# A change to a kernel

A Trainium2 kernel in raw Bass. Each change is traced through the code before it is run; then its result is given, and at the end why.

## The inputs

From the reference program:

~~~python
D_MODEL = 1024
BATCH = 1
SEQ = 1024
DEPTH = 1
DEC_BATCH = 1
DEC_SEQ = 2048
PAST_LEN = 128
D_MIX = D_MODEL
SSD_WIDTH = D_MIX // 2
SSD_HEADDIM = 64
SSD_HEADS = SSD_WIDTH // SSD_HEADDIM
SSD_GROUPS = 2
SSD_STATE = 128
SSD_CONV = 5
SSD_CHUNK = 128
SSD_CONV_CH = SSD_WIDTH + 2 * SSD_GROUPS * SSD_STATE
S5_WIDTH = D_MIX - SSD_WIDTH
S5_GROUP_CH = 16
S5_GROUPS = S5_WIDTH // S5_GROUP_CH
S5_STATE = 64
S5_MIN_DECAY = 1e-4
IN_COLS = SSD_WIDTH + SSD_CONV_CH + 2 * SSD_HEADS + S5_WIDTH
N_EXPERTS = 16
N_EXPERT_GROUPS = 4
EXPERTS_PER_GROUP = N_EXPERTS // N_EXPERT_GROUPS
TOP_K = 2
D_EXPERT = D_MODEL // 2
MOE_BLOCK = 128
DEEPNORM_ALPHA = (2 * DEPTH) ** 0.25
DEEPNORM_BETA = (8 * DEPTH) ** -0.25
LN_EPS = 1e-5
RMS_EPS = 1e-5
kernel_name = 'hymba_ssd_s5_deepnorm_moe_encoder'
~~~

The reference program's inputs, by name, type and shape:

~~~text
x_prompt: float32 [1, 1024, 1024]
x_sample: float32 [1, 2048, 1024]
c_prompt: float32 [1, 1024]
c_sample: float32 [1, 1024]
w_ada: float32 [1, 1024, 6144]
b_ada: float32 [1, 6144]
w_in: float32 [1, 1024, 2064]
conv_w: float32 [1, 5, 1024]
conv_b: float32 [1, 1024]
ssd_a_log: float32 [1, 2, 8]
ssd_dt_bias: float32 [1, 2, 8]
ssd_d: float32 [1, 8]
ssd_norm_w: float32 [1, 512]
s5_lam_re: float32 [1, 2, 32, 64]
s5_lam_im: float32 [1, 2, 32, 64]
s5_log_step: float32 [1, 2, 32]
s5_b_re: float32 [1, 32, 64, 16]
s5_b_im: float32 [1, 32, 64, 16]
s5_c_re: float32 [1, 2, 32, 16, 64]
s5_c_im: float32 [1, 2, 32, 16, 64]
s5_d: float32 [1, 512]
s5_w_glu: float32 [1, 512, 512]
s5_b_glu: float32 [1, 512]
w_out: float32 [1, 1024, 1024]
ln1_g: float32 [1, 1024]
ln1_b: float32 [1, 1024]
ln2_g: float32 [1, 1024]
ln2_b: float32 [1, 1024]
w_router: float32 [1024, 16]
b_router: float32 [16]
w_gate: float32 [1, 16, 1024, 512]
w_up: float32 [1, 16, 1024, 512]
w_down: float32 [1, 16, 512, 1024]
~~~

## The kernel

This version passes the check below. Parts that the changes do not touch are left out, as marked.

~~~python
from contextlib import ExitStack
import numpy as np
import concourse.bass as bass
from concourse import mybir
F32 = mybir.dt.float32
I32 = mybir.dt.int32
ALU = mybir.AluOpType
ACT = mybir.ActivationFunctionType
AX = mybir.AxisListType
P = 128
D = 1024
SAMPLE, PROMPT = 2048, 1024
TOK = SAMPLE + PROMPT
KT = D // P
WIDE = 512
NWIDE = TOK // WIDE
WIDE_SAMPLE = SAMPLE // WIDE
TPW = WIDE // P
NT = TOK // P
NT_SAMPLE = SAMPLE // P
EPS = 1e-5
ALPHA = 2.0 ** 0.25
SSD = 512
HEADS, HD = 8, 64
STATE = 128
CONV_CH, TAPS = 1024, 5
CT = CONV_CH // P
HALO = TAPS // 2
# ... lines 29 to 31 left out
PAIRS = G5 // 2
T5 = 16
C_S, C_P = SAMPLE // T5, PROMPT // T5
C_ALL = C_S + C_P
HALF = T5 * CH5 // P
SPK = T5 // HALF
NE, NG, EPG, DE = 16, 4, 4, 512
STREAMS, BLK = 2, 64
# ... lines 40 to 42 left out
class Semaphores:
# ... lines 44 to 46 left out
    def __call__(self, name, pool_dma=False):
        if self.free and not pool_dma:
            s = self.free.pop()
        else:
            s = self.ctx.enter_context(self.nc.semaphore(f"count{self.made}_{name}"))
# ... lines 52 to 63 left out
class Steps:
    def __init__(self, eng, sem, turn=None, per_turn=0, before=0):
        self.eng, self.sem, self.turn, self.per_turn, self.n, self.before = eng, sem, turn, per_turn, 0, before
    def done(self, ins):
        ins.then_inc(self.sem, 1)
        self.n += 1
    def wait(self, back=0):
        at = self.before + self.n - back
        self.eng.wait_ge(self.sem, at if self.turn is None else self.turn * self.per_turn + at)
    def then(self, ins):
        self.done(ins)
        self.wait()
    def end_turn(self):
        assert self.n == self.per_turn, (self.n, self.per_turn)
def seq_of(turn, turns_of_sample):
    return turn // turns_of_sample
def constants(C, pool, made):
    steps = Steps(pool, made)
    steps.done(pool.memset(C.ident[:], 0.0))
    for t in (C.le, C.ge, C.gt, C.lt, C.ones):
        steps.done(pool.memset(t[:], 1.0))
    steps.done(pool.memset(C.minus_half[:], -0.5))
    steps.wait()
    for t, sign, op, fill in ((C.ident, 1, ALU.not_equal, 1.0), (C.le, 1, ALU.is_ge, 0.0), (C.ge, -1, ALU.is_ge, 0.0),
                              (C.gt, -1, ALU.is_gt, 0.0), (C.lt, 1, ALU.is_gt, 0.0)):
# ... lines 89 to 101 stand in the diff
        ct, cs = sb("ct", [P, 2, KT]), sb("cs", [P, KT, 2])
        wt = sb("wt", [P, BUFS, KS, N])
        rows, bias = sb("rows", [2, N]), sb("bias", [2, N])
        c_in, b_in, act_c, mm, kept, added, out = (S(n) for n in ("c_in", "b_in", "act_c", "mm", "kept", "added", "out"))
        w_in = [S(f"w_in{j}") for j in range(BUFS)]
        with nc.Block() as block:
            @block.sync
            def _(sp):
                def load(n):
                    sp.dma_start(wt[:, n % BUFS], w[:, n * KS:(n + 1) * KS, lo:hi]).then_inc(w_in[n % BUFS], 16)
                sp.dma_start(ct[:], c_all.rearrange("s (p k) -> p s k", p=P)).then_inc(c_in, 16)
                for n in range(BUFS):
                    load(n)
                for s in range(2):
                    sp.dma_start(bias[s:s + 1, :], b_ada[:, lo:hi]).then_inc(b_in, 16)
                for n in range(BUFS, PIECES):
                    sp.wait_ge(mm, n - BUFS + 1)
                    load(n)
                sp.wait_ge(added, 1)
                sp.dma_start(mod[:, lo:hi], rows[:]).then_inc(out, 16)
# ... lines 122 to 130 stand in the diff
                act.activation(cs[:], ct[:].rearrange("p s k -> p k s"), ACT.Silu).then_inc(act_c, 1)
                act.wait_ge(mm, PIECES)
                for b in range(BANKS):
                    act.activation(rows[:, b * WIDE:(b + 1) * WIDE], C.bank[b][0:2, :], ACT.Copy).then_inc(kept, 1)
            @block.tensor
            def _(pe):
                pe.wait_ge(act_c, 1)
                for n in range(PIECES):
                    pe.wait_ge(w_in[n % BUFS], n // BUFS * 16 + 16)
                    for i in range(KS):
                        k = n * KS + i
                        for b in range(BANKS):
                            mul = pe.matmul(C.bank[b][0:2, :], cs[:, k, :], wt[:, n % BUFS, i, b * WIDE:(b + 1) * WIDE], start=k == 0, stop=k == KT - 1)
# ... lines 144 to 150 stand in the diff
    OUTS = CT + 2 * TPW
    RING = 4
    XB = SSD // P + 2
    UNITS = TPW * XB // 4
    START, END = {0, WIDE_SAMPLE}, {WIDE_SAMPLE - 1, NWIDE - 1}
    LAST = NWIDE - 1
    ADA, DT32 = 4, 32
    x, conv_w, conv_b = A["x"], A["conv_w"], A["conv_b"]
    w_ada, w_in_dram = A["w_ada"][0].rearrange("(p k) n -> p k n", p=P), A["w_in"][0].rearrange("(p k) n -> p k n", p=P)
    W_PARTS = ((XBC0, XBC0 + SSD), (XBC0 + SSD, DT0 + DT32), (Z0, Z0 + SSD), (DT0 + DT32, IN_COLS))
    with ExitStack() as ctx:
        sb = lambda n, s: ctx.enter_context(nc.sbuf_tensor("pro_" + n, s, F32))
# ... lines 163 to 171 left out
        rows = sb("rows", [P, TPW * XB * P])
        part, pick = sb("part", [P, WIDE]), sb("pick", [P, 2 * HEADS])
        turned, ring, dt_bank, dt_turned = C.bank[0:2], C.bank[2:2 + RING], C.bank[6], C.bank[7]
# ... lines 175 to 178 left out
        ada_rows, ada_bank, mod_bank = rows[:, 0:WIDE], C.bank[2], C.bank[3]
# ... lines 180 to 200 left out
        with nc.Block() as block:
            @block.sync
            def _(sp):
# ... lines 204 to 211 left out
                def store_rows(m):
                    sp.wait_ge(unit_kept, (m + 1) * UNITS)
                    sp.dma_start(xb[m * WIDE:(m + 1) * WIDE, :].rearrange("(a p) n -> p a n", p=P),
                                 rows[:].rearrange("p (a n) -> p a n", a=TPW)).then_inc(rows_stored, 16)
                def load_ada(k):
                    sp.dma_start(ada_w[:, k % ADA], w_ada[:, k, 0:2 * D]).then_inc(ada_here[k % ADA], 16)
# ... lines 218 to 224 left out
                for q, (lo, hi) in enumerate(W_PARTS):
                    sp.dma_start(w[:, :, lo:hi], w_in_dram[:, :, lo:hi]).then_inc(w_in_here[q], 16)
# ... lines 227 to 252 left out
            def _(dve):
# ... lines 254 to 263 left out
                def right_edge(m, c):
                    at = raw[:, c, HALO + WIDE:2 * HALO + WIDE]
# ... lines 266 to 270 left out
                def convolve(m, channels):
# ... lines 272 to 274 left out
                    for k in range(TAPS):
                        for i, c in enumerate(channels):
# ... lines 277 to 281 left out
                            else:
                                chain.wait(back=len(channels) - 1 - (i if k == TAPS - 1 else 0))
# ... lines 284 to 289 left out
                def left_edge(m, c):
                    at = raw[:, c, 0:HALO]
                    dve.wait_ge(convolved, (m - 1) * CT + c + 1)
                    if m in START:
                        dve.memset(at, 0.0).then_inc(edged, 1)
                    else:
                        dve.tensor_copy(at, raw[:, c, WIDE:WIDE + HALO]).then_inc(edged, 1)
# ... lines 297 to 325 left out
            def _(pe):
# ... lines 327 to 379 left out
                for m in range(NWIDE):
                    j = m % 2
                    pe.wait_ge(h_ready, (m + 1) * KT)
                    for o in range(OUTS):
# ... lines 384 to 388 left out
                        for k in range(KT):
                            if o < CO:
                                left, right = w[:, k, XBC0 + o * P:XBC0 + (o + 1) * P], ht[:, j, k, :]
                            else:
                                a = (o - CO) % TPW
                                at = Z0 if o < CO + TPW else U0
# ... lines 395 to 469 left out
def back_and_states(nc, C, S, dt_bias, a_log, xb, u, turned_dram, hb_dram):
    H2 = 2 * HEADS
    BOTH = 2 * T5 * CH5
    QUARTERS, RING = 4, 4
    OWN = SSD // QUARTERS
    PER = PAIRS // QUARTERS
    PRE = 6
    with ExitStack() as ctx:
        sb = lambda n, s: ctx.enter_context(nc.sbuf_tensor("bas_" + n, s, F32))
        bias, alog, decay = sb("bias", [P, H2]), sb("alog", [P, H2]), sb("decay", [P, H2])
        v, w_dt, to_end = (sb(n, [P, NT, H2]) for n in ("v", "w_dt", "to_end"))
        rows, xw = sb("rows", [P, 2, SSD + 2 * STATE]), sb("xw", [P, 2, SSD])
# ... lines 482 to 487 left out
        t1, t2 = sb("t1", [P, 2, T5 * CH5]), sb("t2", [P, 2, T5 * CH5])
        ub, wb, sums, back_y = C.bank[0:2], C.bank[2:4], C.bank[4:6], C.bank[6:8]
        decay_sums = [C.bank[5 + n // 2][:, n % 2 * NT * HEADS:(n % 2 + 1) * NT * HEADS].rearrange("p (c h) -> p c h", h=HEADS) for n in range(6)]
        here, soft, expd, summed, decayed = (S(n) for n in ("here", "soft", "expd", "summed", "decayed"))
        weighted, states, held_ready, carried, zeroed, zero_stored = (
            S(n) for n in ("weighted", "states", "held_ready", "carried", "zeroed", "zero_stored"))
        picked_s, picked_p, dve_made, turned, ut_ready, turned_w, w_ready, added, read_out = (
# ... lines 495 to 497 left out
        wide = lambda t: t.unsqueeze(2).to_broadcast([P, HEADS, HD])
# ... lines 499 to 508 left out
        with nc.Block() as block:
            @block.sync
            def _(sp):
# ... lines 512 to 518 left out
                def load_rows(i):
                    if i >= 2:
                        sp.wait_ge(states, i - 1)
                    c = chunk_of(i)
                    sp.dma_start(rows[:, i % 2, :], xb[c * P:(c + 1) * P, :]).then_inc(rows_here[i % 2], 16)
# ... lines 524 to 528 left out
                def chunk(i, j):
                    if i + 2 < NT:
                        load_rows(i + 2)
                    sp.wait_ge(carried, i + 1)
                    sp.dma_start(hb_dram[slot_of(chunk_of(i))], hb[:, i % RING, :]).then_inc(hb_stored[i % RING], 16)
                sp.dma_start(bias[:], dt_bias.to_broadcast([P, H2])).then_inc(here, 16)
                sp.dma_start(alog[:], a_log.to_broadcast([P, H2])).then_inc(here, 16)
# ... lines 536 to 543 left out
                for j in range(2):
                    sp.wait_ge(stored[j], 16 * PAIRS // 2)
# ... lines 546 to 549 left out
            def _(pool):
                def pair(m, j):
                    q = m // PER
                    pool.wait_ge(u_here[q % 2], q // 2 * 32 + 32)
                    if m >= 2:
                        pool.wait_ge(turned, m - 1)
                    for g in range(2):
                        at = (m % PER * 2 + g) * CH5
                        put = pool.tensor_copy(pp[:, j, g * T5 * CH5:(g + 1) * T5 * CH5].rearrange("p (t i) -> p t i", i=CH5)[:, ::-1],
                                               up[:, q % 2, :, at:at + CH5])
                    put.then_inc(picked_p, 1)
                def chunk(i, j):
# ... lines 562 to 565 left out
                    if i >= 2:
                        pool.wait_ge(states, i - 1)
                    pool.tensor_tensor(by_head(xw[:, j, :]), by_head(rows[:, j, 0:SSD]), wide(C.dt_to_end[:, c, bwd]), ALU.mult).then_inc(weighted, 1)
# ... lines 569 to 571 left out
            def _(dve):
# ... lines 573 to 575 left out
                dve.wait_ge(here, 32)
# ... lines 577 to 584 left out
                def prepare(m, j):
                    q = m // PER
                    dve.wait_ge(u_here[q % 2], q // 2 * 32 + 32)
                    if m >= 2:
                        dve.wait_ge(turned, m - 1)
                    for g in range(2):
                        at = (m % PER * 2 + g) * CH5
                        put = dve.tensor_copy(ps[:, j, g * T5 * CH5:(g + 1) * T5 * CH5].rearrange("p (t i) -> p t i", i=CH5)[:, ::-1],
                                              us[:, q % 2, :, at:at + CH5])
                    put.then_inc(picked_s, 1)
                    if m >= 2:
                        dve.wait_ge(turned_w, m - 1)
                    power = [C.power_w[c][:, m].unsqueeze(3).to_broadcast([P, 2, T5, CH5]) for c in range(2)]
# ... lines 598 to 610 left out
                def chunk(i, j):
                    c = chunk_of(i)
                    if not opens(i):
                        dve.wait_ge(carried, i)
                        dve.tensor_tensor(by_head(held[:]), by_head(hb[:, (i - 1) % RING, :]), wide(C.whole[:, c, bwd]), ALU.mult).then_inc(held_ready, 1)
                        dve.wait_ge(held_ready, i - sum(opens(n) for n in range(i)) + 1)
                    dve.wait_ge(states, i + 1)
                    if i >= RING:
                        dve.wait_ge(hb_stored[i % RING], i // RING * 16)
                    if opens(i):
                        dve.tensor_copy(hb[:, i % RING, :], back_y[j][:, :]).then_inc(carried, 1)
                    else:
                        dve.tensor_tensor(hb[:, i % RING, :], held[:], back_y[j][:, :], ALU.add).then_inc(carried, 1)
                in_order(pair, chunk)
            @block.scalar
            def _(act):
                steps = Steps(act, expd)
                act.wait_ge(here, 32)
                steps.done(act.activation(decay[:], alog[:], ACT.Exp))
                act.wait_ge(soft, 3)
                steps.then(act.activation(w_dt[:], w_dt[:], ACT.Exp))
                steps.then(act.activation(w_dt[:], w_dt[:], ACT.Ln, bias=1.0))
                for n, to in enumerate((C.from_start[:, :, fwd], to_end[:, :, fwd], C.whole[:, :, fwd],
                                        C.from_start[:, :, bwd], to_end[:, :, bwd], C.whole[:, :, bwd])):
                    act.wait_ge(summed, n // 2 * 2 + 2)
                    steps.done(act.activation(to, decay_sums[n], ACT.Exp))
                def read(m):
                    act.wait_ge(added, m + 1)
# ... lines 639 to 647 stand in the diff
                    if m >= 2:
                        act.wait_ge(stored[j], m // 2 * 16)
                        act.wait_ge(added, m - 1)
                    for s, (at, n) in enumerate(((0, C_S), (C_S, C_P))):
                        act.activation(ut[:, j, :, :, at:at + n].rearrange("p g k c -> p (g k) c"),
                                       ub[s][:, 0:4 * n].rearrange("p (a c) -> p a c", c=n), ACT.Copy).then_inc(ut_ready, 1)
                    if m:
                        read(m - 1)
                    act.wait_ge(turned_w, m + 1)
                    for r in range(2):
                        act.activation(w[:, j, r].rearrange("p k d n -> p (k d n)"), wb[r][:, :], ACT.Copy).then_inc(w_ready, 1)
                in_order(pair, lambda i, j: None)
                read(PAIRS - 1)
            @block.tensor
            def _(pe):
                def turn_u(m, j):
# ... lines 664 to 666 left out
                    for g in range(2):
                        for k in range(HALF):
                            n = g * HALF + k
                            pe.transpose(ub[0][:, n * C_S:(n + 1) * C_S], ps[:, j, n * P:(n + 1) * P], C.ident[0:C_S, 0:C_S])
                            tr = pe.transpose(ub[1][:, n * C_P:(n + 1) * C_P], pp[:, j, n * P:(n + 1) * P], C.ident[0:C_P, 0:C_P])
                    tr.then_inc(turned, 1)
# ... lines 673 to 700 left out
                def chunk(i, j):
# ... lines 702 to 704 left out
                    if i >= 2:
                        pe.wait_ge(carried, i - 1)
# ... lines 707 to 709 left out
                    mul.then_inc(states, 1)
# ... lines 711 to 716 left out
def scan_forward(nc, C, S, xb, bc, zs, hb_dram, d_skip, y_ssd):
    with ExitStack() as ctx:
        sb = lambda n, s: ctx.enter_context(nc.sbuf_tensor("fwd_" + n, s, F32))
        h_fore, hb = sb("h_fore", [P, 4, SSD]), sb("hb", [P, 2, SSD])
        rows, chan, z = sb("rows", [P, 2, SSD + 2 * STATE]), sb("chan", [P, 2, 4, P]), sb("z", [P, 2, SSD])
# ... lines 722 to 728 left out
        cb, seg, self_y, fore_y, back_y, states = (C.bank[0], C.bank[1:3], C.bank[3], C.bank[4], C.bank[5], C.bank[6:8])
# ... lines 730 to 733 left out
        weighted, mixed, off_read, carried, summed, normed = (
# ... lines 735 to 737 left out
        wide = lambda t, n: t.rearrange("p a h -> p (a h)").unsqueeze(2).to_broadcast([P, HEADS, n])
# ... lines 739 to 746 left out
        def chunks(eng, body, last=NT):
# ... lines 748 to 750 left out
        with nc.Block() as block:
            @block.sync
            def _(sp):
                def load(m, j, later=True):
# ... lines 755 to 757 left out
                    sp.dma_start(rows[:, j, :], xb[piece(m), :]).then_inc(rows_here[j], 16)
# ... lines 759 to 774 left out
            def _(pool):
                def prepare(m, j):
                    pool.wait_ge(seg_mm, m)
                    pool.nop(nofuse=True)
                    pool.tensor_tensor(sums_b[:], tri(C.ge), wide(C.adt[:, one(m), bwd], P), ALU.mult).then_inc(masked, 1)
# ... lines 780 to 784 left out
                    pool.tensor_tensor(by_head(xw[:, j, :]), by_head(rows[:, j, 0:SSD]),
                                       wide(C.dt_to_end[:, one(m), fwd], HD), ALU.mult).then_inc(xw_ready, 1)
                    pool.tensor_tensor(by_head(skip[:, j, :]), by_head(rows[:, j, 0:SSD]),
                                       d[:].unsqueeze(2).to_broadcast([P, HEADS, HD]), ALU.mult).then_inc(skipped, 1)
# ... lines 789 to 861 left out
            def _(act):
# ... lines 863 to 873 left out
                def weights(m):
                    act.wait_ge(weighted, m)
                    act.nop(nofuse=True)
                    for h in range(HEADS):
                        put = act.activation(weight_f[:, h, :], C.le[:], ACT.Copy, scale=flat(C.dt[:, one(m), h:h + 1]))
                    put.then_inc(weight_f_made, 1)
                    for h in range(HEADS):
                        put = act.activation(weight_b[:, h, :], C.ge[:], ACT.Copy, scale=flat(C.dt[:, one(m), HEADS + h:HEADS + h + 1]))
# ... lines 882 to 889 left out
                def sums_fore(m):
                    act.wait_ge(seg_mm, m)
                    act.nop(nofuse=True)
                    for h in range(HEADS):
                        put = act.activation(sums_f[:, h, :], C.le[:], ACT.Copy, scale=flat(C.adt[:, one(m), h:h + 1]))
# ... lines 895 to 919 left out
            def _(dve):
                def begin(m, j):
                    at = one(m)
# ... lines 923 to 981 left out
def s5_tables(C, S, room, lam_re, lam_im, log_step, b_re, b_im, d_skip):
    PD = PAIRS * 2
# ... lines 984 to 992 left out
    power = [view((T5 + 1) * PD).rearrange("p (n q) -> p n q", q=PD) for n in range(2)]
    t1, t2 = (view(8 * PD).rearrange("p (n q) -> p n q", q=PD) for n in range(2))
    u1, u2 = (view(PD * CH5).rearrange("p (a d i) -> p a d i", d=2, i=CH5) for n in range(2))
    d5 = view(SSD)[0:CH5, :]
    here, done, powers_spread = S("here"), S("done"), S("powers_spread")
    def load(sp):
        for to, a in ((lr, lam_re), (li, lam_im), (b[0], b_re), (b[1], b_im)):
            sp.dma_start(to[:], a).then_inc(here, 16)
        for g in range(2):
            sp.dma_start(ls[g * N5:(g + 1) * N5, :], log_step[g:g + 1, :].to_broadcast([N5, PD])).then_inc(here, 16)
        sp.dma_start(d5[:], d_skip.to_broadcast([CH5, SSD])).then_inc(here, 16)
    def compute(dve):
        steps = Steps(dve, done)
        ts = lambda o, a, s1, op0, s2=None, op1=ALU.bypass: steps.then(dve.tensor_scalar(o, a, s1, s2, op0, op1))
        tt = lambda o, a, c, op: steps.then(dve.tensor_tensor(o, a, c, op))
        stt = lambda o, a, s, c, op0, op1: steps.then(
            dve.scalar_tensor_tensor(out=o, in0=a, scalar=s, in1=c, op0=op0, op1=op1))
        A = {n: t[:] for n, t in v.items()}
# ... lines 1011 to 1027 left out
        dve.wait_ge(here, 16 * 7)
# ... lines 1029 to 1062 left out
        for of, out, by_k in ((A["x"], A["sin"], 0.0), (A["p"], A["cos"], 1.0)):
# ... lines 1064 to 1075 left out
        while n < T5:
            by = [power[c][:, n:n + 1, :].to_broadcast([P, n, PD]) for c in range(2)]
# ... lines 1078 to 1083 left out
        for c in range(2):
            steps.then(dve.tensor_copy(C.carry_re[:, c, :], power[0][:, T5, :]))
        C.powers_made = steps.n
        ts(C.carry_im[:, 0, :], power[1][:, T5, :], -1.0, ALU.mult)
        steps.then(dve.tensor_copy(C.carry_im[:, 1, :], power[1][:, T5, :]))
# ... lines 1089 to 1093 left out
        for out, op, (p, q) in (("fr", ALU.add, (("cos", lr), ("sin", li))), ("fi", ALU.subtract, (("sin", lr), ("cos", li)))):
# ... lines 1095 to 1098 left out
        f = [A[n].rearrange("p (a d) -> p a d", d=2).unsqueeze(3).to_broadcast([P, PAIRS, 2, CH5]) for n in ("fr", "fi")]
        bb = [t[:].unsqueeze(2).to_broadcast([P, PAIRS, 2, CH5]) for t in b]
        for out, op, (p, q) in ((0, ALU.subtract, ((0, 0), (1, 1))), (1, ALU.add, ((0, 1), (1, 0)))):
            tt(u1[:], f[p[0]], bb[p[1]], ALU.mult)
            tt(u2[:], f[q[0]], bb[q[1]], ALU.mult)
            tt(C.b_bar[:, :, out], u1[:], u2[:], op)
    def spread(pool):
        pool.wait_ge(done, C.powers_made)
        for c in range(2):
            w = power[c][:].rearrange("p q (a d) -> p a d q", d=2)
            pool.tensor_copy(C.power_w[c][:, :, 0, :], w[:, :, 0, 0:T5])
            pool.tensor_copy(C.power_w[c][:, :, 1, :], w[:, :, 1, T5 - 1::-1])
# ... lines 1111 to 1136 stand in the diff
    Q = T5 + 1
    TC = T5 * CH5
    LAGS = 2 * T5 - 1
    STORED_AT = (PAIRS // 2, PAIRS * 3 // 4, PAIRS)
    with ExitStack() as ctx:
        sb = lambda n, s: ctx.enter_context(nc.sbuf_tensor("out5_" + n, s, F32))
        c = [sb(f"c{n}", [P, PAIRS, 2, CH5]) for n in range(2)]
        e = sb("e", [P, BUFS, 2, 2, Q * CH5])
        t1, t2 = sb("t1", [P, 2, Q * CH5]), sb("t2", [P, 2, Q * CH5])
# ... lines 1146 to 1148 left out
        ut = sb("ut", [P, BUFS, 2, HALF, C_ALL])
        st = sb("st", [P, 2, 2, 2, C_ALL])
        ys, yp = sb("ys", [C_S, T5, SSD]), sb("yp", [C_P, T5, SSD])
# ... lines 1152 to 1156 left out
        with nc.Block() as block:
            @block.sync
            def _(sp):
                sp.dma_start(c[0][:], c_re).then_inc(c_here, 16)
                sp.dma_start(c[1][:], c_im).then_inc(c_here, 16)
                for m in range(PAIRS):
                    j, own = m % BUFS, m // BUFS * 16 + 16
# ... lines 1164 to 1168 left out
                    sp.wait_ge(lags_stored[j], own)
                    for g in range(2):
                        for k in range(HALF):
                            rows = bass.AP(tensor=kernels.tensor, offset=((j * 2 + g) * CH5 * LAGS * CH5) + k * SPK * CH5,
                                           ap=[[CH5, SPK], [LAGS * CH5, CH5], [1, TC]])
                            sp.dma_start(toe[:, j, g, k, :], rows).then_inc(toe_here[j], 16)
                sp.wait_ge(out, 32 * len(STORED_AT))
            @block.gpsimd
            def _(pool):
                def pick_b(m):
                    if m >= BUFS:
                        pool.wait_ge(kernel_mm, m - BUFS + 1)
                    pool.tensor_copy(bs[:, m % BUFS], C.b_bar[:, m].rearrange("p r d i -> p r d i")).then_inc(b_picked, 1)
                def enter(m):
                    j = m % 2
# ... lines 1184 to 1195 stand in the diff
                    pick_b(m)
                pool.wait_ge(zeroed, 1)
                for m in range(PAIRS):
                    enter(m)
                    if m + AHEAD < PAIRS:
                        pick_b(m + AHEAD)
            @block.vector
            def _(dve):
                steps, lag = Steps(dve, dve_made), Steps(dve, lag_steps)
                four = lambda x: x.rearrange("p d (q i) -> p d q i", i=CH5)
                def entering(m):
# ... lines 1207 to 1209 left out
                    power = [C.power_y[r][:, m].unsqueeze(3).to_broadcast([P, 2, Q, CH5]) for r in range(2)]
                    cc = [c[r][:, m].unsqueeze(2).to_broadcast([P, 2, Q, CH5]) for r in range(2)]
                    steps.done(dve.tensor_tensor(four(t1[:]), cc[0], power[0], ALU.mult))
                    steps.then(dve.tensor_tensor(four(t2[:]), cc[1], power[1], ALU.mult))
                    steps.then(dve.tensor_tensor(e[:, j, 0], t1[:], t2[:], ALU.subtract))
                    steps.done(dve.tensor_tensor(four(t1[:]), cc[0], power[1], ALU.mult))
                    steps.then(dve.tensor_tensor(four(t2[:]), cc[1], power[0], ALU.mult))
                    steps.then(dve.scalar_tensor_tensor(out=e[:, j, 1], in0=t1[:], scalar=-1.0, in1=t2[:], op0=ALU.mult, op1=ALU.subtract))
                def kernel_lags(m):
# ... lines 1219 to 1221 left out
                    to = lags[:, j]
# ... lines 1223 to 1228 left out
                    for g in range(2):
                        lag.wait(back=0)
# ... lines 1231 to 1280 left out
            def _(act):
                def store(first, last):
                    act.wait_ge(gelued, 4 * last)
# ... lines 1284 to 1297 left out
def load_across(eng, to, row, sem):
    eng.dma_start(to, row.to_broadcast([P, row.shape[-1]])).then_inc(sem, 16)
def mix_out(nc, C, S, y_ssd, yg, x, mod, W, v_dram, h_dram):
# ... lines 1301 to 1304 left out
    with ExitStack() as ctx:
        sb = lambda n, s: ctx.enter_context(nc.sbuf_tensor("mix_" + n, s, F32))
# ... lines 1307 to 1317 left out
        gate_here, wg_here, wo_here, wr_here, scale_here, norm_here, ya_here, yb_here, one_added, turned, taken, gated, mixed, mix_read, ln, rooted, h_made = (
# ... lines 1319 to 1325 left out
        with nc.Block() as block:
            @block.sync
            def _(sp):
                def load_y(m):
                    wide = bass.ds(m * WIDE, WIDE) if not isinstance(m, int) else slice(m * WIDE, (m + 1) * WIDE)
                    sp.dma_start(yb[:], yg[wide, :].rearrange("(a p) n -> p a n", p=P)).then_inc(yb_here, 16)
                    sp.dma_start(ya[:], y_ssd[wide, :].rearrange("(a p) n -> p a n", p=P)).then_inc(ya_here, 16)
                def load_x(m, j):
                    wide = bass.ds(m * WIDE, WIDE) if not isinstance(m, int) else slice(m * WIDE, (m + 1) * WIDE)
                    sp.dma_start(xt[:, j], x[wide, :].rearrange("(a p) n -> p a n", p=P)).then_inc(x_here[j], 16)
# ... lines 1336 to 1338 left out
                for s in range(2):
                    for kind, to, here in ((4, scale, scale_here), (2, g1, norm_here), (3, shift, norm_here)):
                        sp.dma_start(to[:, s, :], mod[s:s + 1, kind * D:(kind + 1) * D].to_broadcast([P, D])).then_inc(here, 16)
# ... lines 1342 to 1423 left out
            def in_order(turn_gate, products, turn_h, logits, summed):
                def wide(m, j, more=True, first=False):
                    for a in range(TPW):
                        of = (m, a - 2) if a >= 2 else None if first else (m - 1, a + 2)
                        products(m, j, a, 0)
                        if of:
                            logits(*of)
                        products(m, j, a, 1, range(0, KT // 2))
                        if of:
                            summed(*of)
                        products(m, j, a, 1, range(KT // 2, KT))
                        if a:
                            turn_h(m, a - 1)
                        elif not first:
                            turn_h(m - 1, TPW - 1)
                    if more:
                        turn_gate(m + 1, 1 - j)
                return wide
            @block.tensor
            def _(pe):
# ... lines 1444 to 1488 left out
                wide = in_order(turn_gate, products, turn_h, logits, summed)
# ... lines 1490 to 1505 left out
            def _(act):
# ... lines 1507 to 1520 left out
                def turn_h(m, a):
                    n, r = m * TPW + a, a % 2
                    rows = bass.ds(n * P, P) if not isinstance(n, int) else slice(n * P, (n + 1) * P)
# ... lines 1524 to 1569 left out
def route(nc, C, S, b_router, w_gate, w_up, w_down):
    with ExitStack() as ctx:
        sb = lambda n, s, dt=F32: ctx.enter_context(nc.sbuf_tensor("rou_" + n, s, dt))
# ... lines 1573 to 1575 left out
        top, top2, one = sb("top", [P, NT]), sb("top2", [P, NT]), sb("one", [P, NT])
        group, group_tie = sb("group", [P, NT, NG]), sb("group_tie", [P, NT, NG])
        down_i, down = sb("down_i", [P, NE], I32), sb("down", [P, NE])
        base, base_b = sb("base", [P, NT + 1, NE]), sb("base_b", [P, NT + 1, NE])
# ... lines 1580 to 1590 left out
        SLOTS = 2 * NT // 4
# ... lines 1592 to 1598 left out
        with nc.Block() as block:
# ... lines 1600 to 1620 left out
            def _(dve):
# ... lines 1622 to 1729 left out
                for s in range(STREAMS):
                    last = dve.tensor_copy(C.sink[:, s, :], real[s * BLK:(s + 1) * BLK, :])
# ... lines 1732 to 1760 left out
def last_norm(nc, S, ctx, half, v_dram, v_summed, ln_g_row, ln_b_row, out_sample, out_prompt):
    BUFS = 6
# ... lines 1763 to 1766 left out
    sb = lambda n, s: ctx.enter_context(nc.sbuf_tensor("las_" + n, s, F32))
# ... lines 1768 to 1771 left out
        S(n) for n in ("last_w_here", "totalled", "centre_found", "squared", "rooted", "centred", "shifted"))
# ... lines 1773 to 1776 left out
    def loads(sp):
        def store(n):
            to, at = (out_sample, n) if n < NT_SAMPLE else (out_prompt, n - NT_SAMPLE)
# ... lines 1780 to 1839 left out
def experts(nc, C, S, h_dram, mod, w_gate, w_up, w_down, v_dram, ln_g, ln_b, out_sample, out_prompt):
# ... lines 1841 to 1843 left out
    with ExitStack() as ctx:
        sb = lambda n, s, dt=F32: ctx.enter_context(nc.sbuf_tensor("exp_" + n, s, dt))
# ... lines 1846 to 1852 left out
        picked, turned, gate_mm, up_mm, down_mm, silu_done, hid_done, hid_turned, out0_read, out1_read = (
# ... lines 1854 to 1871 left out
        with nc.Block() as block:
            @block.sync
            def _(sp):
# ... lines 1875 to 1885 left out
                here = experts_of(1)
                load(1, wg, gv, wg_here, gate_mm, *here)
                load(1, wu, uv, wu_here, up_mm, *here)
                with sp.Fori(2, NBLK) as b:
                    last, here = experts_of(b - 1), experts_of(b)
# ... lines 1891 to 1899 left out
            def _(pool):
# ... lines 1901 to 1911 left out
                def add_rows(b, j, first=False):
# ... lines 1913 to 1919 left out
                    for s in range(STREAMS):
                        rows = slice(s * BLK, (s + 1) * BLK)
# ... lines 1922 to 1944 left out
            def _(pe):
                def hidden(b, j, of, bank, here, done, read):
                    for s in range(STREAMS):
                        pe.wait_ge(here[s], b * 16 + 16)
                    pe.wait_ge(read, b)
                    pe.wait_ge(turned, b + 1)
                    pe.nop(nofuse=True)
                    for k in range(KT):
                        for s in range(STREAMS):
                            rows = slice(s * BLK, (s + 1) * BLK)
                            mul = pe.matmul(bank[rows, :], ht[:, j, k, rows], of[:, s, k * DE:(k + 1) * DE], start=k == 0, stop=k == KT - 1)
                    mul.then_inc(done, 1)
                def down(b, j):
# ... lines 1958 to 1960 left out
                    for bank, read, q in ((out0, out0_read, 0), (out1, out1_read, 1)):
                        pe.wait_ge(read, b)
                        pe.nop(nofuse=True)
                        for k in range(KD):
                            for s in range(STREAMS):
                                rows = slice(s * BLK, (s + 1) * BLK)
# ... lines 1967 to 1977 left out
                def last():
# ... lines 1979 to 1983 left out
            def _(act):
# ... lines 1985 to 1988 left out
                def result(b, j):
                    act.wait_ge(out1_read, b)
                    act.nop(nofuse=True)
                    act.activation(scale[:], g2[:, 0, :], ACT.Copy, scale=C.row_gate[:, 0, one(b)]).then_inc(half_scale, 1)
# ... lines 1993 to 1998 left out
                def last():
# ... lines 2000 to 2006 left out
            def _(dve):
                def turn(b, j, reused=True):
# ... lines 2009 to 2012 left out
                    dve.transpose(ht[:, j].rearrange("p k (a q) -> p a k q", a=QUADS),
                                  h[:, j].rearrange("p a (i k) -> p a k i", k=KT)).then_inc(turned, 1)
# ... lines 2015 to 2050 left out
                def last():
# ... lines 2052 to 2056 left out
                blocks(dve, body, first, last)
# ... lines 2058 to 2061 left out
def encoder(nc, A, out_sample, out_prompt):
    def scratch(name, shape, dt=F32):
        return nc.dram_tensor(name, shape, dt, kind="Internal").ap()
    with ExitStack() as ctx:
        C = Kept()
        S = Semaphores(nc, ctx)
        kept = lambda name, shape, dt=F32: ctx.enter_context(nc.sbuf_tensor(name, shape, dt))
        C.ident, C.le, C.ge, C.gt, C.lt, C.ones = (kept(n, [P, P]) for n in ("ident", "le", "ge", "gt", "lt", "ones"))
        C.minus_half = kept("minus_half", [P, 1])
        C.bank = [ctx.enter_context(nc.psum_tensor(f"bank{b}", [P, WIDE], F32)) for b in range(8)]
        mod = scratch("mod", [2, 6 * D])
# ... lines 2073 to 2076 left out
        with ExitStack() as front:
            own = lambda n, s: front.enter_context(nc.sbuf_tensor(n, s, F32))
            C.power_y = [own(f"power_y{c}", [P, PAIRS, 2, T5 + 1]) for c in range(2)]
            C.power_w = [own(f"power_w{c}", [P, PAIRS, 2, T5]) for c in range(2)]
            C.carry_re, C.carry_im = own("carry_re", [P, 2, 2 * PAIRS]), own("carry_im", [P, 2, 2 * PAIRS])
            C.b_bar = own("b_bar", [P, PAIRS, 2, 2, CH5])
            C.d5_diag = own("d5_diag", [CH5, G5, CH5])
            C.dt_raw = own("dt_raw", [P, NT, 2 * HEADS])
# ... lines 2085 to 2091 stand in the diff
            with ExitStack() as of_dt:
                C.dt, C.adt, C.dt_to_end, C.from_start, C.whole = (
                    of_dt.enter_context(nc.sbuf_tensor(n, [P, NT, 2 * HEADS], F32)) for n in ("dt", "adt", "dt_to_end", "from_start", "whole"))
# ... lines 2095 to 2103 stand in the diff
        C.source, C.sink = kept("source", [P, QUADS, NBLK], I32), kept("sink", [BLK, STREAMS, NBLK], I32)
        C.row_gate = kept("row_gate", [P, 2, NBLK])
        v, h = scratch("v", [TOK + P, D]), scratch("h", [TOK, D])
        mix_out(nc, C, S, y_ssd, yg, A["x"], mod, A, v, h)
        C.route_ranked = 73
        C.wg, C.wu, C.wd = (kept(n, [P, 2, KT * DE]) for n in ("wg", "wu", "wd"))
        C.wg_here, C.wu_here, C.wd_here = ([ctx.enter_context(nc.semaphore(f"{n}_here{j}")) for j in range(2)] for n in ("wg", "wu", "wd"))
        route(nc, C, S, A["b_router"], A["w_gate"][0], A["w_up"][0], A["w_down"][0])
        experts(nc, C, S, h, mod, A["w_gate"][0], A["w_up"][0], A["w_down"][0], v, A["ln2_g"], A["ln2_b"], out_sample, out_prompt)
def layout(a):
# ... lines 2114 to 2126 left out
    by_state = lambda x: t(x.reshape(2, PAIRS, 2, N5).transpose(2, 3, 1, 0).reshape(P, 2 * PAIRS))
    a["s5_lam_re"], a["s5_lam_im"] = by_state(a["s5_lam_re"][0]), by_state(a["s5_lam_im"][0])
    a["s5_log_step"] = t(a["s5_log_step"][0].reshape(2, PAIRS, 2).transpose(2, 1, 0).reshape(2, 2 * PAIRS))
    for n in ("s5_b_re", "s5_b_im"):
        a[n] = t(a[n][0].reshape(PAIRS, 2, N5, CH5).transpose(1, 2, 0, 3).reshape(P, PAIRS, CH5))
# ... lines 2132 to 2147 left out
~~~

## The check

Each version is built for the chip and then run in the instruction-level simulator with its race detector on. The run must end, and the outputs must be finite and agree with the reference within bounds. A version can fail by a data race, a semaphore race, a deadlock, NaN or inf, wrong values, a read of memory that it has not written, or a refusal by the build. The simulator fills memory that was never written with NaN and refuses most reads of bytes that still belong to an earlier tile. The race detector takes semaphore waits and drains, with what follows from them, as order. Queue order serves between TensorE's matmuls and transposes, except in the row-tile case below; on another engine it does not order a compute instruction's write after an earlier compute instruction's read, whatever the distance. It also counts as data races, when nothing orders them, two engines on one PSUM bank and 32-partition quadrant, reads included; two matmuls from different row tiles of one tiling mode into one bank and quadrant; and two Pool instructions in which different Q7 cores both read or both write the same 16 partitions, the cores being counted from each operand's start partition. A wait on an engine's compute instruction covers its earlier compute instructions. Most reads of SBUF or PSUM bytes last written under another tensor's name are refused, padding included.

## Change 1, to the kernel above

~~~diff
--- before.py
+++ after.py
@@ -89,13 +89,13 @@
         steps.done(pool.affine_select(out=t[:], in_=t[:], compare_op=op, fill=fill, base=0, pattern=[[sign, P]],
                                       channel_multiplier=-sign))
     return steps.n
-def adapt(nc, C, S, c_all, w_ada, b_ada, mod, kinds, beside):
+def adapt(nc, C, S, c_all, w_ada, b_ada, mod, kinds, on_vector, pool_first, pool_last):
     lo, hi = kinds.start * D, kinds.stop * D
     N = hi - lo
     BANKS = N // WIDE
     KS = 2 * 2 * D // N
     PIECES = KT // KS
-    BUFS = 4
+    BUFS = 3
     w = w_ada.rearrange("(p k) n -> p k n", p=P)
     with ExitStack() as ctx:
         sb = lambda n, s: ctx.enter_context(nc.sbuf_tensor(f"ada{lo}_{n}", s, F32))
@@ -122,9 +122,11 @@
                 sp.wait_ge(out, 16)
             @block.gpsimd
             def _(pool):
+                pool_first(pool)
                 pool.wait_ge(b_in, 32)
                 pool.wait_ge(kept, BANKS)
                 pool.tensor_tensor(rows[:], rows[:], bias[:], ALU.add).then_inc(added, 1)
+                pool_last(pool)
             @block.scalar
             def _(act):
                 act.wait_ge(c_in, 16)
@@ -144,7 +146,7 @@
                     mul.then_inc(mm, 1)
             @block.vector
             def _(dve):
-                beside(dve)
+                on_vector(dve)
     S.clear()
 def project(nc, C, S, A, zs, u, xb, bc):
     CO = CT
@@ -639,9 +641,9 @@
                     for d in range(2):
                         way = slice(None, None, -1) if d else slice(None)
                         x = sums[d][:, 0:2 * C_ALL].rearrange("p (r c) -> p c r", r=2)
-                        to = C.states[:, :, :, :, m * 2 + d]
-                        act.activation(to[:, 0:C_S, :, 0], x[:, 0:C_S, :][:, way, :], ACT.Copy)
-                        put = act.activation(to[:, 0:C_P, :, 1], x[:, C_S:C_ALL, :][:, way, :], ACT.Copy)
+                        to = C.states[:, :, :, m * 2 + d]
+                        act.activation(to[:, 0:C_S, :], x[:, 0:C_S, :][:, way, :], ACT.Copy)
+                        put = act.activation(to[:, C_S:C_ALL, :], x[:, C_S:C_ALL, :][:, way, :], ACT.Copy)
                     put.then_inc(read_out, 1)
                 def pair(m, j):
                     act.wait_ge(turned, m + 1)
@@ -1111,26 +1113,68 @@
             pool.tensor_copy(C.power_y[c][:, :, 0, :], w[:, :, 0, :])
             pool.tensor_copy(C.power_y[c][:, :, 1, :], w[:, :, 1, ::-1]).then_inc(powers_spread, 1)
     return load, compute, spread, powers_spread
-def s5_carry(dve, C, done, t1, t2):
-    before = 0
-    for lo, hi, seqs, unroll in ((1, C_P, 2, 7), (C_P, C_S, 1, 8)):
-        by = lambda t: t[:].unsqueeze(2).to_broadcast([P, 2, seqs, 2 * PAIRS])
-        turns = (hi - lo) // unroll
-        assert turns * unroll == hi - lo
+def s5_carry(C, S, sb):
+    SEGS, LEN, COLS = C_ALL // C_P, C_P, 2 * PAIRS
+    UNROLL, BY_DVE = 7, 44
+    turns = (LEN - 1) // UNROLL
+    assert turns * UNROLL == LEN - 1 and C_S == 2 * LEN
+    t1, t2 = sb("t1", [P, SEGS, 2, COLS]), sb("t2", [P, SEGS, 2, COLS])
+    powers, s1, s2 = sb("powers", [P, LEN, 2, COLS]), sb("s1", [P, LEN, 2, COLS]), sb("s2", [P, LEN, 2, COLS])
+    turned = sb("turned", [P, 2, COLS])
+    stepped, powers_made, joined, dve_joins, pool_joins = (S(n) for n in ("stepped", "powers_made", "joined", "dve_joins", "pool_joins"))
+    segs = C.states[:].rearrange("p (s k) r n -> p s k r n", s=SEGS)
+    POWERS = 2 + 6 * 6
+    def make_powers(pool):
+        steps = Steps(pool, powers_made)
+        tt = lambda o, a, c, op: steps.then(pool.tensor_tensor(o, a, c, op))
+        steps.done(pool.tensor_copy(powers[:, 0, 0, :], C.carry_re[:, 0, :]))
+        steps.then(pool.tensor_copy(powers[:, 0, 1, :], C.carry_im[:, 1, :]))
+        n = 1
+        while n < LEN:
+            by = [powers[:, n - 1:n, c, :].to_broadcast([P, n, COLS]) for c in range(2)]
+            x = [powers[:, 0:n, c, :] for c in range(2)]
+            a, b = s1[:, 0:n, 0, :], s2[:, 0:n, 0, :]
+            for out, op, pairs in ((0, ALU.subtract, ((0, 0), (1, 1))), (1, ALU.add, ((0, 1), (1, 0)))):
+                for t, (p, q) in zip((a, b), pairs):
+                    tt(t, x[p], by[q], ALU.mult)
+                tt(powers[:, n:2 * n, out, :], a, b, op)
+            n *= 2
+        assert steps.n == POWERS, steps.n
+    def join(eng, sem, lo, hi):
+        steps = Steps(eng, sem)
+        rows = lambda t: t[:, lo:hi]
+        here = segs[:, 1, lo:hi]
+        wide = lambda a: a.unsqueeze(1).to_broadcast([P, hi - lo, 2, COLS])
+        power = lambda c: powers[:, lo:hi, c, :].unsqueeze(2).to_broadcast([P, hi - lo, 2, COLS])
+        steps.done(eng.tensor_tensor(rows(s1), power(0), wide(segs[:, 0, LEN - 1]), ALU.mult))
+        steps.done(eng.tensor_tensor(rows(s2), power(1), wide(turned[:]), ALU.mult))
+        steps.wait(back=1)
+        steps.then(eng.tensor_tensor(here, here, rows(s1), ALU.add))
+        steps.then(eng.tensor_tensor(here, here, rows(s2), ALU.add))
+    def on_vector(dve):
+        by = lambda t: t[:].unsqueeze(1).to_broadcast([P, SEGS, 2, COLS])
         with dve.Fori(0, turns) as t:
-            steps = Steps(dve, done, t, 4 * unroll, before)
-            for n in range(unroll):
-                k = t * unroll + lo + n
-                at = lambda n: C.states[:, bass.ds(n, 1), :, 0:seqs, :].rearrange("p k r s n -> p (k r) s n")
+            steps = Steps(dve, stepped, t, 4 * UNROLL)
+            for n in range(UNROLL):
+                k = t * UNROLL + 1 + n
+                at = lambda n: segs[:, :, bass.ds(n, 1), :, :].rearrange("p s k r n -> p s (k r) n")
                 last, here = at(k - 1), at(k)
-                steps.done(dve.tensor_tensor(t1[:, :, 0:seqs, :], by(C.carry_re), last, ALU.mult))
-                steps.done(dve.tensor_tensor(t2[:, ::-1, 0:seqs, :], by(C.carry_im)[:, ::-1], last, ALU.mult))
+                steps.done(dve.tensor_tensor(t1[:], by(C.carry_re), last, ALU.mult))
+                steps.done(dve.tensor_tensor(t2[:, :, ::-1, :], by(C.carry_im)[:, :, ::-1], last, ALU.mult))
                 steps.wait(back=1)
                 dve.nop(nofuse=True)
-                steps.then(dve.tensor_tensor(here, here, t1[:, :, 0:seqs, :], ALU.add))
-                steps.then(dve.tensor_tensor(here, here, t2[:, :, 0:seqs, :], ALU.add))
+                steps.then(dve.tensor_tensor(here, here, t1[:], ALU.add))
+                steps.then(dve.tensor_tensor(here, here, t2[:], ALU.add))
             steps.end_turn()
-        before += 4 * (hi - lo)
+        dve.wait_ge(powers_made, POWERS)
+        dve.tensor_scalar(turned[:, 0, :], segs[:, 0, LEN - 1, 1, :], -1.0, None, ALU.mult).then_inc(joined, 1)
+        dve.tensor_copy(turned[:, 1, :], segs[:, 0, LEN - 1, 0, :]).then_inc(joined, 1)
+        dve.wait_ge(joined, 2)
+        join(dve, dve_joins, 0, BY_DVE)
+    def on_pool(pool):
+        pool.wait_ge(joined, 2)
+        join(pool, pool_joins, BY_DVE, LEN)
+    return on_vector, make_powers, on_pool
 def s5_outputs(nc, C, S, turned_dram, kernels, c_re, c_im, yg):
     BUFS = 3
     AHEAD = 2
@@ -1184,12 +1228,12 @@
                     if m >= 2:
                         pool.wait_ge(enter_mm, m - 1)
                     for d in range(2):
-                        x = C.states[:, :, :, :, m * 2 + d].rearrange("p k r s -> p r k s")
-                        for s, (at, n) in enumerate(((0, C_S), (C_S, C_P))):
+                        x = C.states[:, :, :, m * 2 + d].rearrange("p k r -> p r k")
+                        for at, n in ((0, C_S), (C_S, C_P)):
                             if d == 0:
-                                put = pool.tensor_copy(st[:, j, :, d, at + 1:at + n], x[:, :, 0:n - 1, s])
+                                put = pool.tensor_copy(st[:, j, :, d, at + 1:at + n], x[:, :, at:at + n - 1])
                             else:
-                                put = pool.tensor_copy(st[:, j, :, d, at:at + n - 1][:, :, ::-1], x[:, :, 0:n - 1, s])
+                                put = pool.tensor_copy(st[:, j, :, d, at:at + n - 1][:, :, ::-1], x[:, :, at:at + n - 1])
                     put.then_inc(entered, 1)
                 pool.memset(st[:], 0.0).then_inc(zeroed, 1)
                 for m in range(AHEAD):
@@ -2085,7 +2129,7 @@
             with ExitStack() as of_w_in:
                 C.w_in = of_w_in.enter_context(nc.sbuf_tensor("w_in", [P, KT, IN_COLS], F32))
                 project(nc, C, S, A, zs, u, xb, bc)
-            C.states = own("states", [P, C_S, 2, 2, 2 * PAIRS])
+            C.states = own("states", [P, C_ALL, 2, 2 * PAIRS])
             turned = scratch("turned", [PAIRS, P, 2 * HALF * C_ALL])
             kernels = scratch("kernels", [3, 2, CH5, (2 * T5 - 1) * CH5])
             h_back = scratch("h_back", [NT + 2, P, SSD])
@@ -2095,9 +2139,9 @@
                 back_and_states(nc, C, S, A["ssd_dt_bias"], A["ssd_a_log"], xb, u, turned, h_back)
                 scan_forward(nc, C, S, xb, bc, zs, h_back, A["ssd_d"], y_ssd)
             with ExitStack() as of_carry:
-                t1, t2 = (of_carry.enter_context(nc.sbuf_tensor(n, [P, 2, 2, 2 * PAIRS], F32)) for n in ("car_t1", "car_t2"))
-                carried = S("carried")
-                adapt(nc, C, S, A["c"], A["w_ada"][0], A["b_ada"], mod, range(2, 6), beside=lambda dve: s5_carry(dve, C, carried, t1, t2))
+                on_vector, pool_first, pool_last = s5_carry(
+                    C, S, lambda n, s: of_carry.enter_context(nc.sbuf_tensor("car_" + n, s, F32)))
+                adapt(nc, C, S, A["c"], A["w_ada"][0], A["b_ada"], mod, range(2, 6), on_vector, pool_first, pool_last)
             s5_outputs(nc, C, S, turned, kernels, A["s5_c_re"], A["s5_c_im"], yg)
         C.logits, C.gate = kept("logits", [P, NT, NE]), kept("gate", [P, NT, 2])
         C.expert, C.other = kept("expert", [P, STREAMS, NBLK], I32), kept("other", [P, STREAMS, NBLK], I32)
~~~

### Trace

1. The hunks in order.
 - `adapt` takes `on_vector, pool_first, pool_last`; `BUFS` goes 4→3, shrinking `wt` and `w_in`.
 - The Pool block calls `pool_first`, then does the bias add, then calls `pool_last`. The Vector block calls `on_vector`.
 - `read(m)` writes `C.states[:, :, :, m*2+d]`, with the prompt at `C_S:C_ALL`.
 - `s5_carry` is rewritten: buffers `t1, t2, powers, s1, s2, turned`; semaphores `stepped, powers_made, joined, dve_joins, pool_joins`.
 - `enter` reads the new layout at `at:at + n - 1`.
 - `states` becomes `[P, C_ALL, 2, 2*PAIRS]`, and the call site is updated.

2. Constants. C_S=128, C_P=64, C_ALL=192, PAIRS=16, COLS=32. So SEGS=3, LEN=64, turns=63//7=9 and 9·7=63. `C_S == 2 * LEN` gives 128=128. Both asserts hold.

3. Does it fit? `states` is 192·64·4=49152 B (was 65536). The carry buffers are 2·768 + 3·16384 + 256 = 50944. In `adapt`, N=4096 and KS=1, so `wt` is 49152, `rows`+`bias` 32768, `ct`+`cs` 128. The other printed tensors: six [P,P] and `minus_half` 3076, `power_y` 4352, `power_w` 4096, carries 512, `b_bar` 4096, `d5_diag` 2048, `dt_raw` 1536. The sum is 201860 B. Against the ≈208 KiB usable per partition in the Trainium skill's "SBUF — State Buffer" page (212992), about 11 KB is left.

4. Weight ring at three buffers. Loads 0, 1, 2 go first. Load 3 waits `mm`≥1, so piece 0 has been consumed; load 7 waits `mm`≥5, so piece 4 in slot 1 has been consumed. PE waits n//3·16+16: piece 2 needs 16 on `w_in[2]`, piece 7 needs 48 on `w_in[1]`, which holds pieces 1, 4, 7. Each slot has only one DMA in flight, and the final count matches.

5. States writer and layout. `x` is [P,192,2]. `to[:, 0:C_S, :]` is [P,128,2] and `to[:, C_S:C_ALL, :]` is [P,64,2], matching both reversed slices. Together they write every row, so no state row is read unwritten. These writes precede the carry in an earlier block.

6. Loop indexing. `segs` is [P,3,64,2,32]. `at(n)` takes one k and merges `(k r)`: r steps 32 elements with count 2, k has count 1, so the merge is legal and gives [P,3,2,32], three free dims like other passing `tensor_tensor` operands. Trip 0 runs k=1..7, trip 4 runs 29..35, trip 8 runs 57..63, with `last` at 62 at the end. Nothing leaves a segment.

7. Complex product. `t2[:, :, ::-1]` takes `carry_im` reversed over r times `last`: t2[0] = −im·last[1], t2[1] = im·last[0]. With t1 = re·last, this is the right multiplication. `by` inserts the segment axis at 1, so the reversal at index 2 lands on r.

8. Order in the loop. After two `done` calls, `wait(back=1)` requires t·28+1, so t1 has landed while t2 may still be running. Does the first add overwrite something t2 reads? The t2 product reads rows k−1; the add writes rows k, now interleaved across the three segments but disjoint in bytes. The following `then` requires +3, covering t2 before its use. The last one requires +4 before t1 is rewritten. Trip 8 ends at 252. The loop order closes.

9. `make_powers`. Two copies, then n=1,2,4,8,16,32, six iterations of six `tt`: 2+36=38=`POWERS`. Entry k holds a^(k+1): `by` at n−1 is a^n and x is a^1..a^n, so entries n..2n−1 become a^(n+1)..a^(2n). At n=32 that fills 32..63. Re = re·re−im·im; Im = re·im+im·re. `C.carry_im[:, 1, :]` holds the positive imaginary part. Every `tt` waits for its own completion, so reuse of `s1` and `s2` is ordered. The Trainium skill's GPSIMD reference says consecutive Pool instructions are no barrier between Q7 cores; here the waits stand and all operands start at partition 0.

10. Hand-over to Vector. `dve.wait_ge(powers_made, POWERS)` waits for the final value 38, after all Pool accesses to `powers`, `s1` and `s2` in that phase. `turned` gets −im and re of segment 0's row 63, final after stepped=252. The `tensor_scalar` call omits op1; the passing code gives it explicitly in `ts`, and the default cannot be read here. With a None second scalar, an omitted second operation is a natural form, but this remains a small build risk.

11. Join on Vector, rows 0..43. s1 = power_re·x63, both r. s2 = power_im·[−im63, re63]. The sums are re·re−im·im and re·im+im·re. Operand shapes are [P,44,2,32], with zero steps over r or k. `wait(back=1)` reaches 1 before `here + s1`; its `then` reaches 3, covering s2; the end reaches 4. Local row k gains a^(k+1)·x63, the true continuation of sample chunk 64+k. Segment 2, the prompt, stays separate.

12. Join on Pool, rows 44..63. `pool.wait_ge(joined, 2)` can be met only by both Vector instructions, and a wait on an engine's compute instruction covers its earlier compute instructions, so all scan writes are ordered. Do the two joins overlap? `s1`, `s2` and `here` split at row 44. `segs[:, 0, 63]`, `powers` and `turned` are only read by both. No shared byte is written. All Pool operands are in SBUF, so PSUM is not involved.

13. Deadlock? Pool runs powers, then waits `b_in` and `kept`≥8, then `joined`. The chain SP → PE → Act → `kept` never waits on Vector. Vector waits only on `powers_made`, finished before Pool's other waits. There is no cycle.

14. Semaphore races. `stepped` and `dve_joins` belong to Vector; `powers_made` and `pool_joins` are raised by Pool; `joined` by Vector only. Each wait has one increment source, and the cross-engine waits target final values. `S.clear()` comes after the block, as for the former `carried`; its body is left out.

15. `enter`. x is [P,2,192]. For the sample, `st[..., 1:128]` takes x[0:127], 127 each. For the prompt, `st[..., 129:192]` takes x[128:191], 63 each. The reverse direction has `at:at+n-1` reversed against the same source, as before. The carry block has ended when this reads, and both joins end with a full wait.

16. Numerics. The powers come by repeated squaring with |a|<1, six levels deep, adding about 64 rounding units at most. Underflow goes toward zero and nothing can overflow. Differences stay far below a usual bound.

17. Weighing. No certain fault appears. The riskiest new access is Pool's read and write of `segs[:, 1, 44:64]` beside Vector's rows 0:44; `pool.wait_ge(joined, 2)` and the split at `BY_DVE` close it. The residue is the omitted op1, unprinted allocations against 11 KB of slack, and a race detector coarser than bytes on interleaved segment rows. The forecast is a pass.

Verdict before the run: it passes the check (chance of passing: 86 in 100).

### Result

The version passed the check. It also gave the right result on a Trainium2 chip.

## Why change 1 passed

A near version was refused by the build:

~~~text
AssertionError: ran out of SBUF while allocating tensor ada2048_bias (dt.float32[2, 4096]); need 16384B, have 10944B (base=218400, top=229344)
  line 2189, in kernel: encoder(nc, aps, outs[1], outs[0])
  line 2144, in encoder: adapt(nc, C, S, A["c"], A["w_ada"][0], A["b_ada"], mod, range(2, 6), on_vector, pool_first, pool_last)
  line 104, in adapt: rows, bias = sb("rows", [2, N]), sb("bias", [2, N])
  line 101, in <lambda>: sb = lambda n, s: ctx.enter_context(nc.sbuf_tensor(f"ada{lo}_{n}", s, F32))
~~~

From that version to this one:

~~~diff
--- before.py
+++ after.py
@@ -96,5 +96,5 @@
     KS = 2 * 2 * D // N
     PIECES = KT // KS
-    BUFS = 4
+    BUFS = 3
     w = w_ada.rearrange("(p k) n -> p k n", p=P)
     with ExitStack() as ctx:
~~~

The tightest place is SBUF. Per partition, `powers`, `s1` and `s2` take 16384 B each and `t1`, `t2`, `turned` 1792 B together. The carry buffers so grow from 1024 to 50944 B, while `C.states` gives back only 16384 B.

The line that keeps it legal is `BUFS = 3`: `wt` is `[P, BUFS, KS, N]` with KS=1 and N=4096, 16384 B per slot. The near version differs only by `BUFS = 4`. Its message shows base=218400, top=229344, so 10944 B remained for the 16384 B of `bias`, 5440 B short. One slot fewer puts that base at 202016, and `bias` ends at 218400 with 10944 B free. The deciding rule is the allocator's limit, as its message states it. The version before the change could afford four slots because its carry buffers were small.

Three slots remain ordered: `sp.wait_ge(mm, n - BUFS + 1)` frees a slot before its reload, and `w_in` has one semaphore per slot.

The riskiest new sharing is closed too. Pool's join waits for `joined` to reach 2, which covers the scan. Vector waits for `powers_made` to reach 38, and the joins write rows 0 to 43 and 44 to 63.

The trace in hindsight. The forecast was right. Step 3 decided it: its 201860 B recounts exactly, and with a fourth slot it would be 218244 B, above the 212992 B it used. Its remainder of about 11 KB agrees with the 10944 B that the message implies, so its unprinted-allocation doubt is settled.

Step 13 is false in "Vector waits only on `powers_made`": Vector also waits on `stepped`, `joined` and `dve_joins`, all raised by Vector itself, so no cycle follows. Step 16's "about 64 rounding units at most" was a guess; the pass settles only that the error is within the bounds. Step 10's omitted op1 is settled, since the build accepted it. Step 14 leaned on the left-out body of `S.clear()`.

To carry over. When a change adds large scratch buffers beside a weight ring in SBUF, add every live tensor per partition in bytes, and recheck the ring's reuse waits and per-slot semaphores for the new slot count.
